# Reordering of the feed-forward weight split against the second-matrix split, and an earlier schedule for the post-attention layer norm and its transposes

A Trainium2 kernel in raw Bass, reviewed for correctness before it was run.

## The reference

~~~python
import math
import jax, jax.numpy as jnp
from jax import lax
import numpy as np
D_MODEL = 1024
BATCH = 1
SEQ = 1024
DEPTH = 1
CHUNK = 64
Q_BLOCK = 128
A_HEADS = 8
A_HEAD_DIM = 64
B_Q_HEADS = 16
B_KV_HEADS = 2
B_GROUP = B_Q_HEADS // B_KV_HEADS
B_HEAD_DIM = 64
WINDOW = 128
WINDOW_CHUNKS = WINDOW // CHUNK
NUM_BUCKETS = 32
MAX_DISTANCE = 128
TOTAL_HEADS = A_HEADS + B_Q_HEADS
D_FF = 4 * D_MODEL
DEEPNORM_ALPHA = (2 * DEPTH) ** 0.25
DEEPNORM_BETA = (8 * DEPTH) ** -0.25
LN_EPS = 1e-5
NEG_INF = -1e30
A_QK_WIDTH = A_HEADS * 2 * A_HEAD_DIM
A_V_WIDTH = A_HEADS * 2 * A_HEAD_DIM
B_Q_WIDTH = B_Q_HEADS * B_HEAD_DIM
B_KV_WIDTH = B_KV_HEADS * B_HEAD_DIM
IN_WIDTH = 2 * A_QK_WIDTH + A_V_WIDTH + B_Q_WIDTH + 2 * B_KV_WIDTH + 2 * D_MODEL
kernel_name = 'hybrid_diffattn_swa_sink_gated_deepnorm'
def _split_points():
    sizes = (A_QK_WIDTH, A_QK_WIDTH, A_V_WIDTH, B_Q_WIDTH, B_KV_WIDTH, B_KV_WIDTH, D_MODEL, D_MODEL)
    pts, acc = [], 0
    for s in sizes[:-1]:
        acc += s
        pts.append(acc)
    return pts
def layer_norm(x, g, b):
    xf = x.astype(jnp.float32)
    mu = jnp.mean(xf, axis=-1, keepdims=True)
    var = jnp.mean(jnp.square(xf - mu), axis=-1, keepdims=True)
    y = (xf - mu) * lax.rsqrt(var + LN_EPS) * g.astype(jnp.float32) + b.astype(jnp.float32)
    return y.astype(x.dtype)
def t5_bucket(rel):
    half = NUM_BUCKETS // 2
    max_exact = half // 2
    sign = jnp.where(rel > 0, half, 0)
    n = jnp.abs(rel)
    nf = jnp.maximum(n, 1).astype(jnp.float32)
    large = max_exact + (jnp.log(nf / max_exact) / math.log(MAX_DISTANCE / max_exact) * (half - max_exact)).astype(jnp.int32)
    large = jnp.minimum(large, half - 1)
    return sign + jnp.where(n < max_exact, n, large)
def diff_attention(q, k, v, bias_table, lam, subln_g, lambda_init):
    bsz, s_len = q.shape[0], q.shape[1]
    nblk = s_len // Q_BLOCK
    scale = A_HEAD_DIM ** -0.5
    kpos = jnp.arange(s_len)
    kchunk = kpos // CHUNK
    vf = v.astype(jnp.float32)
    tbl = bias_table.astype(jnp.float32)
    def block(i):
        qb = lax.dynamic_slice_in_dim(q, i * Q_BLOCK, Q_BLOCK, axis=1)
        qpos = i * Q_BLOCK + jnp.arange(Q_BLOCK)
        bias = jnp.transpose(tbl[t5_bucket(kpos[None, :] - qpos[:, None])], (2, 0, 1))
        mask = kchunk[None, :] <= (qpos // CHUNK)[:, None]
        s = jnp.einsum('bqhmd,bkhmd->bhmqk', qb, k).astype(jnp.float32) * scale + bias[None, :, None]
        s = jnp.where(mask, s, NEG_INF)
        p = jax.nn.softmax(s, axis=-1)
        attn = p[:, :, 0] - lam * p[:, :, 1]
        return jnp.einsum('bhqk,bkhe->bqhe', attn, vf)
    o = lax.map(block, jnp.arange(nblk))
    o = jnp.moveaxis(o, 0, 1).reshape(bsz, s_len, A_HEADS, 2 * A_HEAD_DIM)
    o = o * lax.rsqrt(jnp.mean(jnp.square(o), axis=-1, keepdims=True) + LN_EPS) * subln_g.astype(jnp.float32)
    o = o * (1.0 - lambda_init)
    return o.reshape(bsz, s_len, A_HEADS * 2 * A_HEAD_DIM).astype(q.dtype)
def window_attention(q, k, v, bias_table, sinks):
    bsz, s_len = q.shape[0], q.shape[1]
    nblk = s_len // Q_BLOCK
    scale = B_HEAD_DIM ** -0.5
    def band(t):
        tp = jnp.pad(t, ((0, 0), (Q_BLOCK, 0), (0, 0), (0, 0)))
        tb = tp.reshape(bsz, nblk + 1, Q_BLOCK, B_KV_HEADS, B_HEAD_DIM)
        return jnp.concatenate([tb[:, :-1], tb[:, 1:]], axis=2)
    kb, vb = band(k), band(v)
    qb = q.reshape(bsz, nblk, Q_BLOCK, B_KV_HEADS, B_GROUP, B_HEAD_DIM)
    qi = jnp.arange(Q_BLOCK)
    kj = jnp.arange(2 * Q_BLOCK) - Q_BLOCK
    bias = bias_table.astype(jnp.float32)[t5_bucket(kj[None, :] - qi[:, None])]
    bias = bias.reshape(Q_BLOCK, 2 * Q_BLOCK, B_KV_HEADS, B_GROUP).transpose(2, 3, 0, 1)
    qc = qi // CHUNK
    kc = jnp.floor_divide(kj, CHUNK)
    local = (kc[None, :] <= qc[:, None]) & (qc[:, None] - kc[None, :] < WINDOW_CHUNKS)
    valid = (jnp.arange(nblk)[:, None] * Q_BLOCK + kj[None, :]) >= 0
    mask = local[None] & valid[:, None, :]
    s = jnp.einsum('bnqgrd,bnkgd->bngrqk', qb, kb).astype(jnp.float32) * scale + bias
    s = jnp.where(mask[None, :, None, None], s, NEG_INF)
    sink = sinks.astype(jnp.float32).reshape(B_KV_HEADS, B_GROUP)[None, None, :, :, None, None]
    m = jnp.maximum(jnp.max(s, axis=-1, keepdims=True), sink)
    e = jnp.exp(s - m)
    p = e / (jnp.sum(e, axis=-1, keepdims=True) + jnp.exp(sink - m))
    o = jnp.einsum('bngrqk,bnkgd->bnqgrd', p, vb.astype(jnp.float32))
    return o.reshape(bsz, s_len, B_Q_WIDTH).astype(q.dtype)
def setup_inputs(seed: int = 0) -> dict:
    key = jax.random.key(seed)
    ks = jax.random.split(key, 24)
    nrm = jax.random.normal
    f_in = D_MODEL ** -0.5
    col_scale = jnp.concatenate([
        jnp.ones((2 * A_QK_WIDTH,)), jnp.full((A_V_WIDTH,), DEEPNORM_BETA),
        jnp.ones((B_Q_WIDTH + B_KV_WIDTH,)), jnp.full((B_KV_WIDTH,), DEEPNORM_BETA),
        jnp.ones((2 * D_MODEL,))]) * f_in
    return {
        'x': nrm(ks[0], (BATCH, SEQ, D_MODEL)),
        'ln_in_g': 1.0 + 0.02 * nrm(ks[1], (D_MODEL,)),
        'ln_in_b': 0.02 * nrm(ks[2], (D_MODEL,)),
        'rel_bias': 0.5 * nrm(ks[3], (NUM_BUCKETS, TOTAL_HEADS)),
        'w_in': nrm(ks[4], (DEPTH, D_MODEL, IN_WIDTH)) * col_scale,
        'lambda_q1': 0.1 * nrm(ks[5], (DEPTH, A_HEAD_DIM)),
        'lambda_k1': 0.1 * nrm(ks[6], (DEPTH, A_HEAD_DIM)),
        'lambda_q2': 0.1 * nrm(ks[7], (DEPTH, A_HEAD_DIM)),
        'lambda_k2': 0.1 * nrm(ks[8], (DEPTH, A_HEAD_DIM)),
        'subln_g': 1.0 + 0.02 * nrm(ks[9], (DEPTH, 2 * A_HEAD_DIM)),
        'sinks': 0.5 * nrm(ks[10], (DEPTH, B_Q_HEADS)),
        'w_branch_a': nrm(ks[11], (DEPTH, A_V_WIDTH, D_MODEL)) * (DEEPNORM_BETA * A_V_WIDTH ** -0.5),
        'w_branch_b': nrm(ks[12], (DEPTH, B_Q_WIDTH, D_MODEL)) * (DEEPNORM_BETA * B_Q_WIDTH ** -0.5),
        'w_out': nrm(ks[13], (DEPTH, D_MODEL, D_MODEL)) * (DEEPNORM_BETA * f_in),
        'ln1_g': 1.0 + 0.02 * nrm(ks[14], (DEPTH, D_MODEL)),
        'ln1_b': 0.02 * nrm(ks[15], (DEPTH, D_MODEL)),
        'w_ff1': nrm(ks[16], (DEPTH, D_MODEL, D_FF)) * (DEEPNORM_BETA * f_in),
        'w_ff2': nrm(ks[17], (DEPTH, D_FF, D_MODEL)) * (DEEPNORM_BETA * D_FF ** -0.5),
        'ln2_g': 1.0 + 0.02 * nrm(ks[18], (DEPTH, D_MODEL)),
        'ln2_b': 0.02 * nrm(ks[19], (DEPTH, D_MODEL)),
    }
def reference(x, ln_in_g, ln_in_b, rel_bias, w_in, lambda_q1, lambda_k1, lambda_q2, lambda_k2, subln_g, sinks, w_branch_a, w_branch_b, w_out, ln1_g, ln1_b, w_ff1, w_ff2, ln2_g, ln2_b):
    bsz, s_len, _ = x.shape
    pts = _split_points()
    h = layer_norm(x, ln_in_g, ln_in_b)
    for l in range(DEPTH):
        lambda_init = 0.8 - 0.6 * math.exp(-0.3 * l)
        proj = h @ w_in[l]
        qa, ka, va, qb, kb, vb, ga, gb = jnp.split(proj, pts, axis=-1)
        lam = (jnp.exp(jnp.sum(lambda_q1[l].astype(jnp.float32) * lambda_k1[l].astype(jnp.float32)))
               - jnp.exp(jnp.sum(lambda_q2[l].astype(jnp.float32) * lambda_k2[l].astype(jnp.float32)))
               + lambda_init)
        ya = diff_attention(
            qa.reshape(bsz, s_len, A_HEADS, 2, A_HEAD_DIM),
            ka.reshape(bsz, s_len, A_HEADS, 2, A_HEAD_DIM),
            va.reshape(bsz, s_len, A_HEADS, 2 * A_HEAD_DIM),
            rel_bias[:, :A_HEADS], lam, subln_g[l], lambda_init)
        yb = window_attention(
            qb.reshape(bsz, s_len, B_KV_HEADS, B_GROUP, B_HEAD_DIM),
            kb.reshape(bsz, s_len, B_KV_HEADS, B_HEAD_DIM),
            vb.reshape(bsz, s_len, B_KV_HEADS, B_HEAD_DIM),
            rel_bias[:, A_HEADS:], sinks[l])
        merged = jax.nn.sigmoid(ga) * (ya @ w_branch_a[l]) + jax.nn.sigmoid(gb) * (yb @ w_branch_b[l])
        h = layer_norm(DEEPNORM_ALPHA * h + merged @ w_out[l], ln1_g[l], ln1_b[l])
        u = jnp.square(jax.nn.relu(h @ w_ff1[l]))
        h = layer_norm(DEEPNORM_ALPHA * h + u @ w_ff2[l], ln2_g[l], ln2_b[l])
    return h
_drawn_inputs = setup_inputs
def setup_inputs(seed=0):
    import zlib
    import numpy as np
    out = dict(_drawn_inputs(seed))
    spreads = {}
    factors = {'lambda_q1': 200.0,
     'lambda_k1': 5.041,
     'lambda_q2': 7.362,
     'lambda_k2': 8.0,
     'subln_g': 26.971,
     'sinks': 200.0,
     'w_branch_b': 14.882,
     'ln1_g': 7.881,
     'ln1_b': 7.885,
     'ln2_g': 24.738,
     'ln2_b': 24.024}
    for name, (base, spread) in spreads.items():
        noise = np.random.default_rng([zlib.crc32(name.encode()), seed]).standard_normal(out[name].shape)
        drawn = base * np.exp(spread * noise) if base else spread * noise
        out[name] = __import__('jax').numpy.asarray(drawn.astype(out[name].dtype))
    for name, factor in factors.items():
        out[name] = (out[name] * factor).astype(out[name].dtype)
    return out
~~~

## The kernel before

This version passed the check below.

Parts that the change does not touch are left out, as marked.

~~~python
import math
from contextlib import ExitStack
import numpy as np
import concourse.bass as bass
from concourse import mybir
F32 = mybir.dt.float32
F32R = mybir.dt.float32r
ALU = mybir.AluOpType
ACT = mybir.ActivationFunctionType
P = 128
SEQ = 1024
DM = 1024
KT = DM // P
NT = SEQ // P
HALF = 512
CHUNK = 64
HD = 64
A_HEADS = 8
B_HEADS = 16
B_PAIRS = B_HEADS // 2
BUCKETS = 32
D_FF = 4 * DM
FF_STEPS = D_FF // (2 * P)
ALPHA = 2.0 ** 0.25
EPS = 1e-5
MASKED = -1e30
LAMBDA_INIT = 0.2
SCALE = HD ** -0.5
LINE = 384
NEAR = 255
Q_A, K_A, V_A, Q_B, K_B, V_B, G_A, G_B = 0, 1024, 2048, 3072, 4096, 4224, 4352, 5376
TILES = ([(k, h) for h in range(A_HEADS) for k in ("qa", "ka", "va")]
# ... lines 33 to 35 left out
TILE = {t: n for n, t in enumerate(TILES)}
FF0 = TILE[("ff", 0)]
FREED_BY_ACT = ("va", "vb", "ga", "gb")
WO_POOL = (2, 4, 6)
# ... lines 40 to 43 left out
MLP_FREED = freed(False, 2 * FF0 - 1)
BATCHES = []
# ... lines 46 to 59 left out
BATCH = {b: n for n, b in enumerate(BATCHES)}
SCORES = [("a", h, i, m, c) for h in range(A_HEADS) for i in range(NT) for c in range(1 + i // 4) for m in range(2)]
SCORES += [("b", j, s, m, 0) for j in range(B_PAIRS) for s in range(NT // 2) for m in range(2)]
SCORE = {s: n for n, s in enumerate(SCORES)}
HALVES = [2, 1, 1, 1, 1, 2, 2, 2]
def program(nc, x, ln_in_g, ln_in_b, rel_bias, w_in, lambda_q1, lambda_k1, lambda_q2, lambda_k2, subln_g, sinks,
            w_branch_a, w_branch_b, w_out, ln1_g, ln1_b, w_ff1, w_ff2, ln2_g, ln2_b, bucket_onehot, identity, out):
    h_spill = nc.dram_tensor("h_spill", (SEQ, DM), F32, kind="Internal").ap()
    o_spill = nc.dram_tensor("o_spill", (SEQ, DM), F32, kind="Internal").ap()
    mix_spill = nc.dram_tensor("mix_spill", (KT, P, SEQ), F32, kind="Internal").ap()
    bias_line = nc.dram_tensor("bias_line", (A_HEADS + B_HEADS, LINE), F32, kind="Internal").ap()
    bias_rows = nc.dram_tensor("bias_rows", (A_HEADS + B_HEADS, P, LINE), F32, kind="Internal").ap()
    with ExitStack() as ctx:
        def sb(name, shape, dt=F32):
            return ctx.enter_context(nc.sbuf_tensor(name, shape, dt))
        def sem(name):
            return ctx.enter_context(nc.semaphore(name))
# ... lines 77 to 129 left out
        banks = [ctx.enter_context(nc.psum_tensor(f"bank{i}", [P, HALF], F32)) for i in range(8)]
        GEMM, SC, TR, PV = banks[0:2], banks[2:5], banks[5:7], banks[7]
        RING = [banks[2], banks[3], banks[4], banks[7]]
# ... lines 133 to 260 left out
        def _(sp):
# ... lines 262 to 284 left out
            for g in range(3):
                sp.dma_start(bias_rows[8 * g:8 * g + 8],
                             bass.AP(bias_line.tensor, 8 * g * LINE, [[LINE, 8], [0, P], [1, LINE]])).then_inc(rows_dram[g], 16)
            def skewed(head, first, n):
                return bass.AP(bias_rows.tensor, head * P * LINE + NEAR + first, [[LINE - 1, P], [1, n]])
# ... lines 290 to 301 left out
            for n in range(2, FF0):
                kind, i = TILES[n]
                load_weights(n)
                if n == 2:
                    sp.wait_ge(rows_dram[0], 16)
                    load_bias_a(0)
                    for t in range(NT):
                        sp.wait_ge(ln_done, t + 1)
                        sp.dma_start(h_spill[t * P:(t + 1) * P, :], res[:, t, :]).then_inc(spilled, 16)
                if kind == "qa" and i >= 1:
# ... lines 312 to 334 left out
                if kind == "ma" and i == KT - 1:
                    load_weights(n + 1)
                    for t in range(NT):
                        if t < 4:
                            sp.wait_ge(mixed, 2 * (t + 5))
                        else:
                            sp.wait_ge(*wo_split(t - 4))
                        sp.dma_start(mix[:, t % 4, :], w_out[0, t * P:(t + 1) * P, :]).then_inc(wo_loaded[t], 16)
                        if t == 3:
                            load_residual(0)
                    for t in range(1, NT):
                        load_residual(t)
                    for n in (KT - 2, KT - 1):
                        sp.wait_ge(*wo_split(n))
                    sp.dma_start(ln_late[0], row(ln1_g)).then_inc(late_loaded, 16)
                    sp.dma_start(ln_late[1], row(ln1_b)).then_inc(late_loaded, 16)
            ff1 = w_ff1[0].rearrange("(t p) c -> p t c", p=P)
            ff2 = w_ff2[0].rearrange("(n p) c -> p n c", p=P)
            def load_step(s, tiles=2):
                row_tile, col = s * 2, [s * (2 * P) + (n + 1) * P for n in range(tiles)]
                if not isinstance(s, int):
                    row_tile, col = sp.snap(row_tile), [sp.snap(c) for c in col]
                if not isinstance(s, int) or s:
                    sp.wait_ge(w2_lo, s)
                sp.dma_start(w2_raw, ff2[:, bass.ds(row_tile, 2), :]).then_inc(w2_loaded, 16)
                for n in range(tiles):
                    sp.wait_ge(w_lo_done, s * 2 + (FF0 + n + 1))
                    for g in range(2):
                        sp.dma_start(w_raw[:, g * 4:g * 4 + 4, :], ff1[:, g * 4:g * 4 + 4, bass.ds(col[n], P)]).then_inc(raw_loaded, 16)
            load_step(0)
            sp.wait_ge(ln_done, 2 * NT)
            sp.dma_start(ln_late[0], row(ln2_g)).then_inc(late_loaded, 16)
            sp.dma_start(ln_late[1], row(ln2_b)).then_inc(late_loaded, 16)
            with sp.Fori(1, FF_STEPS - 1) as s:
                load_step(s)
            load_step(FF_STEPS - 1, tiles=1)
            for t in range(NT):
                sp.wait_ge(ln_done, 2 * NT + t + 1)
                sp.dma_start(out[0, t * P:(t + 1) * P, :], res[:, t, :]).then_inc(stored, 16)
            sp.wait_ge(stored, 16 * NT)
            sp.wait_ge(spilled, 16 * NT)
            sp.wait_ge(line_dram, 16)
            for c in range(4):
                sp.wait_ge(mix_stored[c], 32)
        @block.tensor
        def _(pe):
            def three(bank, lhs, rhs, start, stop):
                pe.matmul(bank, lhs[0], rhs[0], start=start, stop=False)
                pe.matmul(bank, lhs[0], rhs[1], start=False, stop=False)
                return pe.matmul(bank, lhs[1], rhs[0], start=False, stop=stop)
            def group(n, half, kts=range(KT)):
                g = 2 * n + half
                if kts[0] == 0:
                    pe.wait_ge(w_lo_done, n + 1)
                    if g >= 2:
                        act = TILES[(g - 2) // 2][0] in FREED_BY_ACT
                        pe.wait_ge(freed_act if act else freed_dve, freed(act, g - 2))
                right = y if TILES[n][0] in ("ma", "mb") else hT
                for t in kts:
                    mm = three(GEMM[g % 2][:, :], [a[:, n % 2, t, :] for a in w],
                               [a[:, t, half * HALF:(half + 1) * HALF] for a in right], t == 0, t == KT - 1)
                if kts[-1] == KT - 1:
                    mm.then_inc(gemm_done, 1)
            def transposes(batch):
                n = BATCH[batch]
                if n >= 2:
                    pe.wait_ge(tr_lo, n - 1)
                for at, src in probs_tiles(batch):
                    mm = pe.transpose(TR[n % 2][:, at * P:(at + 1) * P], src, ident[:, :])
                mm.then_inc(tr_done, 1)
            def scores(kind, h, i, c, pieces):
                units = [SCORE[(kind, h, i, m, c)] for m in range(2)]
                if units[1] >= 3:
                    pe.wait_ge(scores_read, units[1] - 2)
                for queries, keys, at in pieces:
                    for left, right in ((0, 0), (0, 1), (1, 0)):
                        for m in range(2):
                            rows = slice(m * HD, (m + 1) * HD)
                            mm = pe.matmul(SC[units[m] % 3][:, at:at + keys.stop - keys.start], q[left][rows, h % 2, queries],
                                           k[right][rows, h % 2 if kind == "a" else 0, keys], start=not (left or right), stop=left == 1)
                            if left == 1 and at == pieces[-1][2]:
                                mm.then_inc(scores_done, 1)
            pe.wait_ge(table_loaded, 3 * 16)
            pe.matmul(GEMM[0][0:A_HEADS + B_HEADS, 0:LINE], table, onehot, start=True, stop=True).then_inc(line_done, 1)
            for t in range(NT):
                pe.wait_ge(ln_done, t + 1)
                for b in range(2):
                    transposes(("h0", t, b))
# ... lines 423 to 432 left out
            def attend_a(h, i):
# ... lines 434 to 437 left out
                for t in range(i + 1):
                    pe.matmul(PV[:, 0:2 * P], pT[0][:, t, :], v_a[:, t, :, :], start=t == 0, stop=False)
                    mm = pe.matmul(PV[:, 0:P], pT[1][:, t, :], v_a[:, t, 0, :], start=False, stop=t == i)
                mm.then_inc(pv_done, 1)
            for h in range(A_HEADS):
                at = 0
# ... lines 444 to 473 left out
            def attend_b(j, s):
# ... lines 475 to 477 left out
                for b in range(2):
                    for m in range(2):
# ... lines 480 to 483 left out
                        for rows, t, slot in terms:
                            first, last = slot == terms[0][2], slot == terms[-1][2]
                            pe.matmul(PV[:, at:at + P], pT[0][rows, slot, :], v_b[rows, t, m, :, :], start=first, stop=False)
                            mm = pe.matmul(PV[:, at:at + HD], pT[1][rows, slot, :], v_b[rows, t, m, 0, :], start=False, stop=last)
                mm.then_inc(pv_done, 1)
            for j in range(B_PAIRS):
                for s in range(NT // 2):
# ... lines 491 to 510 left out
                    else:
                        pe.wait_ge(y_rows, c + 1)
                    for b in range(2):
                        transposes(("y" + kind, c, b))
                    for half in range(2):
                        if (kind, c) != ("b", 0):
                            group(TILE[("g" + kind, c)], half)
                pe.wait_ge(tr_lo, BATCH[("y" + kind, NT - 1, 1)] + 1)
                for c in range(KT):
                    for half in range(2):
                        group(TILE[("m" + kind, c)], half)
            for n in range(KT):
                pe.wait_ge(merged_lo, 2 * n + 2)
                pe.wait_ge(*wo_split(n))
                for g in range(4):
                    t, half = g // 2, g % 2
                    mm = three(RING[g][:, :], [a[:, n, t * P:(t + 1) * P] for a in hT],
                               [a[:, n, half * HALF:(half + 1) * HALF] for a in y], n == 0, n == KT - 1)
                    if n == KT - 1:
                        mm.then_inc(ring_done, 1)
            ring = 4
            for t in range(2, NT + 1):
                if t < NT:
                    for half in range(2):
                        pe.wait_ge(ring_read, ring - 3)
                        for n in range(KT):
                            mm = three(RING[ring % 4][:, :], [a[:, n, t * P:(t + 1) * P] for a in hT],
                                       [a[:, n, half * HALF:(half + 1) * HALF] for a in y], n == 0, n == KT - 1)
                        mm.then_inc(ring_done, 1)
                        ring += 1
                pe.wait_ge(ln_done, NT + t - 1)
                for b in range(2):
                    transposes(("h1", t - 2, b))
            def hidden(s, n, half):
                pe.wait_ge(w_lo_done, s * 2 + (FF0 + n + 1))
                pe.wait_ge(freed_dve, s * 4 + (MLP_FREED + 2 * n + half - 1))
                for t in range(KT):
                    mm = three(GEMM[half][:, :], [a[:, n, t, :] for a in w],
                               [a[:, t, half * HALF:(half + 1) * HALF] for a in hT], t == 0, t == KT - 1)
                mm.then_inc(gemm_done, 1)
            def result(s, slot):
                pe.wait_ge(u_lo, s * 4)
                pe.wait_ge(w2_lo, s)
                for g in range(2 * NT):
                    t, half = g // 2, g % 2
                    pe.wait_ge(ring_read, s * 2 * NT + (g - 3))
                    for n in range(2):
                        mm = three(RING[g % 4][:, :], [a[:, slot, n, t * P:(t + 1) * P] for a in u],
                                   [a[:, slot, n, half * HALF:(half + 1) * HALF] for a in w2], n == 0, n == 1)
                    mm.then_inc(ring_done, 1)
            for n in range(2):
                for half in range(2):
                    if n == 0 and half == 1:
                        pe.wait_ge(ln_done, 2 * NT)
                        for b in range(2):
                            transposes(("h1", NT - 1, b))
                    if n == 0:
                        pe.wait_ge(tr_lo, BATCH[("h1", 4 * half + 3, 1)] + 1)
                    hidden(0, n, half)
            def pe_step(s, slot):
# ... lines 571 to 580 left out
        def _(act):
            splits = [0]
            def split_weights(upto):
                while splits[0] <= min(upto, len(TILES) - 1):
                    n = splits[0]
                    act.wait_ge(raw_loaded, 32 * (n + 1))
                    if n >= 2:
                        act.wait_ge(gemm_done, 2 * (n - 1))
                    act.activation(w[0][:, n % 2], w_raw[:, :, :], ACT.Copy).then_inc(w_hi_done, 1)
                    splits[0] += 1
            def batch_hi(batch, scale=1.0):
                act.wait_ge(tr_done, BATCH[batch] + 1)
                for dst, src in batch_views(batch, 0):
                    ins = act.activation(dst, src, ACT.Copy, scale=scale)
                ins.then_inc(tr_hi, 1)
            def group_hi(n, half):
# ... lines 597 to 601 left out
                if kind in ("qa", "qb"):
                    act.activation(q[0][:, h % 2, cols], src, ACT.Copy, scale=SCALE).then_inc(qk_hi, 1)
                elif kind in ("ka", "kb"):
                    act.activation(k[0][:, h % 2, cols], src, ACT.Copy).then_inc(qk_hi, 1)
                elif kind in ("va", "vb"):
                    act.activation(vT[:, cols], src, ACT.Copy).then_inc(freed_act, 1)
                else:
                    act.activation(res[:, h, cols], src, ACT.Sigmoid).then_inc(freed_act, 1)
# ... lines 610 to 624 left out
            for t in range(NT):
                root(t, t)
                if t == 0:
                    act.wait_ge(line_done, 1)
                    act.activation(line_sb, GEMM[0][0:A_HEADS + B_HEADS, 0:LINE], ACT.Copy).then_inc(line_sb_done, 1)
                if t in (5, 7):
                    split_weights(t // 6)
# ... lines 632 to 648 left out
            def out_rows(n, h, i):
                act.wait_ge(pv_read, n + 1)
                act.wait_ge(inv_ready, n + 1)
                if n >= 4:
                    act.wait_ge(o_stored[n % 4], 16 * (n // 4))
                act.activation(o_rows[:, n % 4, :], o_sum[:, n % 2, 0:P], ACT.Copy, scale=inv[:, i % 2, 0:1]).then_inc(o_scaled, 1)
                if n >= 1:
                    act.wait_ge(sq_done, n)
# ... lines 657 to 692 left out
            for j in range(B_PAIRS):
                for s in range(NT // 2):
                    prev = prev_a(j, s, NT // 2)
                    slot = s % 2
                    if prev[0] >= 0:
                        for b in range(2):
                            batch_hi(("pb",) + prev + (b,))
                    act.wait_ge(max_ready, A_HEADS * NT + j * NT // 2 + s + 1)
                    for b in range(2):
                        first = CHUNK if s or b else P
                        for m in range(2):
                            e = act.activation(s_b[:, slot, b, m, first:], s_b[:, slot, b, m, first:], ACT.Exp,
# ... lines 705 to 712 left out
            for b in range(2):
                batch_hi(("pb", B_PAIRS - 1, NT // 2 - 1, b))
            def out_hi(n):
                act.wait_ge(wo_loaded[n], 16)
                act.activation(y[0][:, n, :], mix[:, n % 4, :], ACT.Copy).then_inc(wo_hi, 1)
            act.wait_ge(sq_done, A_HEADS * NT)
            act.activation(sq_sum[:, :, :], sq_sum[:, :, :], ACT.Sqrt, bias=eps, scale=1.0 / P).then_inc(y_norm, 1)
            for kind in ("b", "a"):
                for c in range(KT):
                    for b in range(2):
                        batch_hi(("y" + kind, c, b), sub_g if kind == "a" else 1.0)
                    split_weights(TILE[("g" + kind, c)] + 1)
                    act.wait_ge(tr_lo, BATCH[("y" + kind, c, 1)] + 1)
                    for half in range(2):
                        group_hi(TILE[("g" + kind, c)], half)
                for c in range(KT):
                    split_weights(TILE[("m" + kind, c)] + 1)
                    if kind == "a":
                        for half in range(2):
                            if c == KT - 1 and half:
                                act.wait_ge(gemm_done, 2 * TILE[("ma", KT - 1)] + 2)
                                out_hi(0)
                            act.wait_ge(mixed, 2 * c + half + 1)
                            cols = slice(half * HALF, (half + 1) * HALF)
                            act.activation(hT[0][:, c, cols], res[:, c, cols], ACT.Copy).then_inc(merged_hi, 1)
            for n in range(1, KT):
                out_hi(n)
            for t in range(NT):
                deviation(NT + t)
                if t >= 1:
                    for b in range(2):
                        batch_hi(("h1", t - 1, b))
            for b in range(2):
                batch_hi(("h1", NT - 1, b))
            def act_step(s, slot, split=(0, 1)):
                act.wait_ge(ring_done, max(s, 1) * 2 * NT if isinstance(s, int) else s * 2 * NT)
                act.wait_ge(w2_loaded, s * 16 + 16)
                act.activation(w2[0][:, slot], w2_raw, ACT.Copy).then_inc(w2_hi, 1)
                for n in range(2):
                    if n in split:
                        act.wait_ge(gemm_done, s * 4 + 2 * (FF0 + n))
                        act.wait_ge(raw_loaded, s * 64 + 32 * (FF0 + n + 2))
                        act.activation(w[0][:, 1 - n], w_raw[:, :, :], ACT.Copy).then_inc(w_hi_done, 1)
                    for half in range(2):
                        act.wait_ge(u_full_done, s * 4 + (2 * n + half + 1))
                        cols = slice(half * HALF, (half + 1) * HALF)
                        act.activation(u[0][:, slot, n, cols], u_full[:, n, cols], ACT.Copy).then_inc(u_hi, 1)
            act_step(0, 0)
            act_step(1, 1)
            with act.Fori(1, FF_STEPS // 2 - 1) as pair:
                for slot in range(2):
                    act_step(pair * 2 + slot, slot)
            act_step(FF_STEPS - 2, 0)
            act_step(FF_STEPS - 1, 1, split=(0,))
            for t in range(NT):
                centre_last(t)
        @block.gpsimd
        def _(pool):
            splits = [0]
            def split_weights(upto):
                while splits[0] <= min(upto, len(TILES) - 1):
                    n = splits[0]
                    pool.wait_ge(w_hi_done, n + 1)
                    pool.tensor_tensor(w[1][:, n % 2], w_raw[:, :, :], w[0][:, n % 2].bitcast(F32), ALU.subtract).then_inc(w_lo_done, 1)
                    splits[0] += 1
            def gain(g, t):
                pool.tensor_tensor(res[:, t, :], res[:, t, :], g, ALU.mult).then_inc(ln_gain, 1)
            def bias_a_rest(h):
                slot = h % 2
                pool.wait_ge(bias_loaded[slot], 16 * (h // 2 + 1))
                pool.tensor_copy(bias_a[:, slot, 0:SEQ - 2 * P], bias_a[:, slot, SEQ - 2 * P:SEQ - 2 * P + 1].broadcast_to([P, SEQ - 2 * P])).then_inc(bias_ready, 1)
            pool.memset(eps, EPS).then_inc(eps_ready, 1)
            pool.wait_ge(ln_in_loaded, 32)
            for t in range(NT):
                pool.wait_ge(ln_centred, t + 1)
                gain(ln_in[0], t)
                if t == 5:
                    split_weights(0)
            split_weights(1)
            for n in range(2, TILE[("gb", 1)] + 1):
                split_weights(n)
                kind, i = TILES[n]
                if kind == "qa" and i >= 1 or n == 2:
                    bias_a_rest(i)
                j = n - TILE[("qb", 0)] - 2
                if n == TILE[("qb", 1)]:
                    pool.wait_ge(probs_ready, A_HEADS * NT)
                    pool.wait_ge(tr_done, BATCH[("pa", A_HEADS - 1, NT - 1, 1)] + 1)
                    pool.memset(s_b[:, :, :, :, 0:CHUNK], 0.0).then_inc(sb_zero, 1)
                if j >= 0:
                    for s in range(NT // 2):
                        o = j * NT // 2 + s
                        pool.wait_ge(pv_read, A_HEADS * NT + o + 1)
                        pool.wait_ge(inv_ready, A_HEADS * NT + o + 1)
                        pool.tensor_tensor(res[:, 2 * s:2 * s + 2, j * P:(j + 1) * P].rearrange("p b (m e) -> p b m e", m=2),
                                           o_sum[:, o % 2, :].rearrange("p (b m e) -> p b m e", b=2, m=2),
                                           inv4[:, o % 2, :].rearrange("p (b m) -> p b m", b=2).unsqueeze(3).broadcast_to([P, 2, 2, HD]),
                                           ALU.mult).then_inc(o_scaled, 1)
            for n in range(TILE[("gb", 2)], TILE[("ff", 0)] + 1):
                split_weights(n)
            for n in WO_POOL:
                pool.wait_ge(wo_hi, n + 1)
                pool.tensor_tensor(y[1][:, n, :], mix[:, n % 4, :], y[0][:, n, :].bitcast(F32), ALU.subtract).then_inc(wo_lo[0], 1)
            def pool_step(s, slot, split=(0, 1)):
                pool.wait_ge(w2_hi, s + 1)
                pool.tensor_tensor(w2[1][:, slot], w2_raw, w2[0][:, slot].bitcast(F32), ALU.subtract).then_inc(w2_lo, 1)
                for n in range(2):
                    if n in split:
                        pool.wait_ge(w_hi_done, s * 2 + (FF0 + n + 2))
                        pool.tensor_tensor(w[1][:, 1 - n], w_raw[:, :, :], w[0][:, 1 - n].bitcast(F32), ALU.subtract).then_inc(w_lo_done, 1)
                    for half in range(2):
                        pool.wait_ge(u_hi, s * 4 + (2 * n + half + 1))
                        cols = slice(half * HALF, (half + 1) * HALF)
                        pool.tensor_tensor(u[1][:, slot, n, cols], u_full[:, n, cols], u[0][:, slot, n, cols].bitcast(F32),
                                           ALU.subtract).then_inc(u_lo, 1)
            pool_step(0, 0)
            pool_step(1, 1)
            with pool.Fori(1, FF_STEPS // 2 - 1) as pair:
                for slot in range(2):
                    pool_step(pair * 2 + slot, slot)
            pool_step(FF_STEPS - 2, 0)
            pool_step(FF_STEPS - 1, 1, split=(0,))
            pool.wait_ge(late_loaded, 64)
            for t in range(NT):
                pool.wait_ge(std_done, 2 * NT + t + 1)
                gain(ln_late[0], t)
        @block.vector
        def _(dve):
            ticks = [0]
            def link(ins):
                ticks[0] += 1
                ins.then_inc(dve_chain, 1)
                dve.wait_ge(dve_chain, ticks[0])
            def batch_lo(batch, scale=None):
                dve.wait_ge(tr_hi, BATCH[batch] + 1)
                for (dst, src), (hi, _) in zip(batch_views(batch, 1), batch_views(batch, 0)):
                    if scale is None:
                        ins = dve.tensor_tensor(dst, src, hi.bitcast(F32), ALU.subtract)
                    else:
                        ins = dve.scalar_tensor_tensor(dst, src, scale, hi.bitcast(F32), ALU.mult, ALU.subtract)
                ins.then_inc(tr_lo, 1)
            def qk_lo(n, half):
                kind, h = TILES[n]
                g = 2 * n + half
                dve.wait_ge(qk_hi, count_of(("qa", "ka", "kb", "qb"), g))
                cols = slice(half * HALF, (half + 1) * HALF)
                src = GEMM[g % 2][:, :]
                dst = q if kind in ("qa", "qb") else k
                hi = dst[0][:, h % 2, cols].bitcast(F32)
                dve.scalar_tensor_tensor(dst[1][:, h % 2, cols], src, SCALE if dst is q else 1.0, hi, ALU.mult, ALU.subtract).then_inc(freed_dve, 1)
            def moments(n, t):
                s = n % 4
                for half in range(2):
                    ins = dve.bn_stats(stats[:, 6 * half:6 * half + 6], res[:, t, half * HALF:(half + 1) * HALF])
                link(ins)
                link(dve.bn_aggr(mean_var[:, 2 * s:2 * s + 2], stats))
                dve.tensor_scalar(neg_mean[:, s:s + 1], mean_var[:, 2 * s:2 * s + 1], -1.0, None, ALU.mult).then_inc(var_ready, 1)
            def norm(n, t, shift):
                s = n % 4
                if NT <= n < 2 * NT:
                    dve.wait_ge(var_ready, n + 1)
                    dve.scalar_tensor_tensor(res[:, t, :], res[:, t, :], neg_mean[:, s:s + 1], ln_late[0], ALU.add, ALU.mult).then_inc(ln_gain, 1)
                dve.wait_ge(std_done, n + 1)
                link(dve.reciprocal(rstd[:, s:s + 1], std[:, s:s + 1]))
                dve.wait_ge(ln_gain, n + 1)
                dve.scalar_tensor_tensor(res[:, t, :], res[:, t, :], rstd[:, s:s + 1], shift, ALU.mult, ALU.add).then_inc(ln_done, 1)
            for t in range(NT + 2):
                if t < NT:
# ... lines 881 to 921 left out
            for h in range(A_HEADS):
# ... lines 923 to 925 left out
                for i in range(NT):
# ... lines 927 to 933 left out
                    for c in range(chunks):
                        for m in range(2):
# ... lines 936 to 939 left out
                            dve.tensor_tensor_reduce(out=s_a[:, slot, m, lo:hi], in0=SC[n % 3][:, 0:hi - lo],
                                                     in1=bias_a[:, h % 2, off + lo:off + hi], scale=1.0, scalar=MASKED,
                                                     op0=ALU.add, op1=ALU.max, accum_out=mx[:, slot, m, c:c + 1]).then_inc(scores_read, 1)
                    dve.wait_ge(scores_read, SCORE[("a", h, i, 1, chunks - 1)] + 1)
                    if chunks == 2:
# ... lines 945 to 972 left out
            for j in range(B_PAIRS):
# ... lines 974 to 976 left out
                for s in range(NT // 2):
# ... lines 978 to 1002 left out
                    link(dve.tensor_tensor(sums4[:, slot, :], sums4[:, slot, :], esink4[:, slot, :], ALU.add))
                    dve.wait_ge(o_scaled, A_HEADS * NT + max(step - 1, 0))
                    dve.reciprocal(inv4[:, slot, :], sums4[:, slot, :]).then_inc(inv_ready, 1)
                    if j + 1 < B_PAIRS and s % 2:
# ... lines 1007 to 1017 left out
            def merged_low(n):
                c, cols = n // 2, slice(n % 2 * HALF, (n % 2 + 1) * HALF)
                dve.wait_ge(merged_hi, n + 1)
                dve.tensor_tensor(hT[1][:, c, cols], res[:, c, cols], hT[0][:, c, cols].bitcast(F32), ALU.subtract).then_inc(merged_lo, 1)
            def over_norms(c):
                dve.wait_ge(o_loaded[c], 16)
# ... lines 1024 to 1029 left out
            for c in range(KT):
                for b in range(2):
                    batch_lo(("yb", c, b))
            dve.wait_ge(freed_act, freed(True, 2 * TILE[("gb", KT - 1)] + 1))
            for c in range(KT):
# ... lines 1035 to 1040 left out
            for c in range(KT):
                if c >= 2:
                    over_norms(c)
                if c >= 1:
                    for b in range(2):
                        batch_lo(("ya", c - 1, b), sub_g)
            for b in range(2):
                batch_lo(("ya", KT - 1, b), sub_g)
            dve.wait_ge(freed_act, freed(True, 2 * TILE[("ga", KT - 1)] + 1))
            for c in range(KT):
                for half in range(2):
                    cols = slice(half * HALF, (half + 1) * HALF)
                    if half == 0:
                        dve.wait_ge(mix_loaded[c % 4], 16 * (c // 4 + 1))
                    gated("ma", c, half, res)
                    dve.wait_ge(freed_dve, freed(False, 2 * TILE[("ma", c)] + half))
                    dve.tensor_tensor(res[:, c, cols], res[:, c, cols], mix[:, c % 4, cols], ALU.add).then_inc(mixed, 1)
                    if c or half:
                        merged_low(2 * c + half - 1)
            for n in range(KT):
                if n not in WO_POOL:
                    dve.wait_ge(wo_hi, n + 1)
                    dve.tensor_tensor(y[1][:, n, :], mix[:, n % 4, :], y[0][:, n, :].bitcast(F32), ALU.subtract).then_inc(wo_lo[1], 1)
                if n == 0:
                    merged_low(2 * KT - 1)
            ring = 0
            for t in range(NT):
                dve.wait_ge(res_loaded[t], 16)
                for half in range(2):
                    cols = slice(half * HALF, (half + 1) * HALF)
                    dve.wait_ge(ring_done, ring + 1)
                    dve.scalar_tensor_tensor(res[:, t, cols], res[:, t, cols], ALPHA, RING[ring % 4][:, :], ALU.mult, ALU.add).then_inc(ring_read, 1)
                    ring += 1
                dve.wait_ge(ring_read, ring)
                moments(NT + t, t)
                if t == 1:
                    dve.wait_ge(late_loaded, 32)
                if t >= 1:
                    norm(NT + t - 1, t - 1, ln_late[1])
                if t >= 2:
                    for b in range(2):
                        batch_lo(("h1", t - 2, b))
            norm(2 * NT - 1, NT - 1, ln_late[1])
            for t in (NT - 2, NT - 1):
                for b in range(2):
                    batch_lo(("h1", t, b))
            def square(s, n, half):
                cols = slice(half * HALF, (half + 1) * HALF)
                k = 2 * n + half
                dve.wait_ge(gemm_done, s * 4 + (2 * FF0 + k + 1))
                if not isinstance(s, int) or s:
                    dve.wait_ge(u_lo, s * 4 + (k - 3))
                dve.tensor_scalar(u_full[:, n, cols], GEMM[half][:, :], 0.0, None, ALU.max).then_inc(freed_dve, 1)
                dve.wait_ge(freed_dve, s * 4 + (MLP_FREED + k + 1))
                dve.tensor_tensor(u_full[:, n, cols], u_full[:, n, cols], u_full[:, n, cols], ALU.mult).then_inc(u_full_done, 1)
            def dve_step(s):
                for n in range(2):
                    for half in range(2):
                        square(s, n, half)
                for g in range(2 * NT):
                    t, cols = g // 2, slice(g % 2 * HALF, (g % 2 + 1) * HALF)
                    dve.wait_ge(ring_done, s * 2 * NT + (g + 1))
                    if isinstance(s, int) and s == 1:
                        ins = dve.scalar_tensor_tensor(res[:, t, cols], res[:, t, cols], ALPHA, RING[g % 4][:, :], ALU.mult, ALU.add)
                    else:
                        ins = dve.tensor_tensor(res[:, t, cols], res[:, t, cols], RING[g % 4][:, :], ALU.add)
                    ins.then_inc(ring_read, 1)
            for n in range(2):
                for half in range(2):
# ... lines 1110 to 1114 left out
            for t in range(NT + 2):
                if t < NT:
                    for half in range(2):
                        cols, g = slice(half * HALF, (half + 1) * HALF), 2 * t + half
                        dve.wait_ge(ring_done, 2 * NT * FF_STEPS + g + 1)
                        dve.tensor_tensor_reduce(out=res[:, t, cols], in0=res[:, t, cols], in1=RING[g % 4][:, :], scale=1.0, scalar=0.0,
                                                 op0=ALU.add, op1=ALU.add, accum_out=stats[:, half:half + 1]).then_inc(ring_read, 1)
                    dve.wait_ge(ring_read, 2 * NT * FF_STEPS + 2 * t + 2)
                    link(dve.tensor_tensor(stats[:, 2:3], stats[:, 0:1], stats[:, 1:2], ALU.add))
                    dve.tensor_scalar(neg_mean[:, t % 4:t % 4 + 1], stats[:, 2:3], -1.0 / DM, None, ALU.mult).then_inc(mean_ready, 1)
                if t == 2:
                    dve.wait_ge(late_loaded, 64)
                if t >= 2:
                    norm(2 * NT + t - 2, t - 2, ln_late[1])
_INS = ['x', 'ln_in_g', 'ln_in_b', 'rel_bias', 'w_in', 'lambda_q1', 'lambda_k1', 'lambda_q2', 'lambda_k2', 'subln_g',
        'sinks', 'w_branch_a', 'w_branch_b', 'w_out', 'ln1_g', 'ln1_b', 'w_ff1', 'w_ff2', 'ln2_g', 'ln2_b']
# ... lines 1131 to 1138 left out
def kernel(**inputs):
# ... lines 1140 to 1146 left out
    for name in _INS + list(constants):
        a = _np.ascontiguousarray(inputs[name] if name in inputs else constants[name])
        arrays[f"in_{name}_dram"] = a
        args.append(nc.dram_tensor(f"in_{name}_dram", a.shape, _mybir.dt.from_np(a.dtype), kind="ExternalInput").ap())
    args.append(nc.dram_tensor("out_0_dram", (1, SEQ, DM), _mybir.dt.float32, kind="ExternalOutput").ap())
# ... lines 1152 to 1155 left out
~~~

## The change

Two waits are taken off the critical path. In each feed-forward step, the load and the high/low split of the next `w_ff1` tile now come before those of the `w_ff2` rows, so ScalarE and GpSimd can prepare `w` while TensorE is still in the previous `result`. After the output projection, each row tile is normalised as soon as its own moments are known rather than one tile later. Its `h1` transposes and their low copies move one tile earlier to match, with tiles 0 and 1 handled together at `t == 2`.

~~~diff
--- before.py
+++ after.py
@@ -353,15 +353,16 @@
             def load_step(s, tiles=2):
                 row_tile, col = s * 2, [s * (2 * P) + (n + 1) * P for n in range(tiles)]
                 if not isinstance(s, int):
                     row_tile, col = sp.snap(row_tile), [sp.snap(c) for c in col]
-                if not isinstance(s, int) or s:
-                    sp.wait_ge(w2_lo, s)
-                sp.dma_start(w2_raw, ff2[:, bass.ds(row_tile, 2), :]).then_inc(w2_loaded, 16)
                 for n in range(tiles):
                     sp.wait_ge(w_lo_done, s * 2 + (FF0 + n + 1))
                     for g in range(2):
                         sp.dma_start(w_raw[:, g * 4:g * 4 + 4, :], ff1[:, g * 4:g * 4 + 4, bass.ds(col[n], P)]).then_inc(raw_loaded, 16)
+                    if n == 0:
+                        if not isinstance(s, int) or s:
+                            sp.wait_ge(w2_lo, s)
+                        sp.dma_start(w2_raw, ff2[:, bass.ds(row_tile, 2), :]).then_inc(w2_loaded, 16)
             load_step(0)
             sp.wait_ge(ln_done, 2 * NT)
             sp.dma_start(ln_late[0], row(ln2_g)).then_inc(late_loaded, 16)
             sp.dma_start(ln_late[1], row(ln2_b)).then_inc(late_loaded, 16)
@@ -528,20 +529,20 @@
                                [a[:, n, half * HALF:(half + 1) * HALF] for a in y], n == 0, n == KT - 1)
                     if n == KT - 1:
                         mm.then_inc(ring_done, 1)
             ring = 4
-            for t in range(2, NT + 1):
-                if t < NT:
-                    for half in range(2):
-                        pe.wait_ge(ring_read, ring - 3)
-                        for n in range(KT):
-                            mm = three(RING[ring % 4][:, :], [a[:, n, t * P:(t + 1) * P] for a in hT],
-                                       [a[:, n, half * HALF:(half + 1) * HALF] for a in y], n == 0, n == KT - 1)
-                        mm.then_inc(ring_done, 1)
-                        ring += 1
-                pe.wait_ge(ln_done, NT + t - 1)
-                for b in range(2):
-                    transposes(("h1", t - 2, b))
+            for t in range(2, NT):
+                for half in range(2):
+                    pe.wait_ge(ring_read, ring - 3)
+                    for n in range(KT):
+                        mm = three(RING[ring % 4][:, :], [a[:, n, t * P:(t + 1) * P] for a in hT],
+                                   [a[:, n, half * HALF:(half + 1) * HALF] for a in y], n == 0, n == KT - 1)
+                    mm.then_inc(ring_done, 1)
+                    ring += 1
+                for before in ((0, 1) if t == 2 else (t - 1,)):
+                    pe.wait_ge(ln_done, NT + before + 1)
+                    for b in range(2):
+                        transposes(("h1", before, b))
             def hidden(s, n, half):
                 pe.wait_ge(w_lo_done, s * 2 + (FF0 + n + 1))
                 pe.wait_ge(freed_dve, s * 4 + (MLP_FREED + 2 * n + half - 1))
                 for t in range(KT):
@@ -738,22 +739,23 @@
             for n in range(1, KT):
                 out_hi(n)
             for t in range(NT):
                 deviation(NT + t)
-                if t >= 1:
+                for before in (() if t < 2 else (0, 1) if t == 2 else (t - 1,)):
                     for b in range(2):
-                        batch_hi(("h1", t - 1, b))
+                        batch_hi(("h1", before, b))
             for b in range(2):
                 batch_hi(("h1", NT - 1, b))
             def act_step(s, slot, split=(0, 1)):
-                act.wait_ge(ring_done, max(s, 1) * 2 * NT if isinstance(s, int) else s * 2 * NT)
-                act.wait_ge(w2_loaded, s * 16 + 16)
-                act.activation(w2[0][:, slot], w2_raw, ACT.Copy).then_inc(w2_hi, 1)
                 for n in range(2):
                     if n in split:
                         act.wait_ge(gemm_done, s * 4 + 2 * (FF0 + n))
                         act.wait_ge(raw_loaded, s * 64 + 32 * (FF0 + n + 2))
                         act.activation(w[0][:, 1 - n], w_raw[:, :, :], ACT.Copy).then_inc(w_hi_done, 1)
+                    if n == 0:
+                        act.wait_ge(ring_done, max(s, 1) * 2 * NT if isinstance(s, int) else s * 2 * NT)
+                        act.wait_ge(w2_loaded, s * 16 + 16)
+                        act.activation(w2[0][:, slot], w2_raw, ACT.Copy).then_inc(w2_hi, 1)
                     for half in range(2):
                         act.wait_ge(u_full_done, s * 4 + (2 * n + half + 1))
                         cols = slice(half * HALF, (half + 1) * HALF)
                         act.activation(u[0][:, slot, n, cols], u_full[:, n, cols], ACT.Copy).then_inc(u_hi, 1)
@@ -813,14 +815,15 @@
             for n in WO_POOL:
                 pool.wait_ge(wo_hi, n + 1)
                 pool.tensor_tensor(y[1][:, n, :], mix[:, n % 4, :], y[0][:, n, :].bitcast(F32), ALU.subtract).then_inc(wo_lo[0], 1)
             def pool_step(s, slot, split=(0, 1)):
-                pool.wait_ge(w2_hi, s + 1)
-                pool.tensor_tensor(w2[1][:, slot], w2_raw, w2[0][:, slot].bitcast(F32), ALU.subtract).then_inc(w2_lo, 1)
                 for n in range(2):
                     if n in split:
                         pool.wait_ge(w_hi_done, s * 2 + (FF0 + n + 2))
                         pool.tensor_tensor(w[1][:, 1 - n], w_raw[:, :, :], w[0][:, 1 - n].bitcast(F32), ALU.subtract).then_inc(w_lo_done, 1)
+                    if n == 0:
+                        pool.wait_ge(w2_hi, s + 1)
+                        pool.tensor_tensor(w2[1][:, slot], w2_raw, w2[0][:, slot].bitcast(F32), ALU.subtract).then_inc(w2_lo, 1)
                     for half in range(2):
                         pool.wait_ge(u_hi, s * 4 + (2 * n + half + 1))
                         cols = slice(half * HALF, (half + 1) * HALF)
                         pool.tensor_tensor(u[1][:, slot, n, cols], u_full[:, n, cols], u[0][:, slot, n, cols].bitcast(F32),
@@ -1072,19 +1075,16 @@
                     dve.scalar_tensor_tensor(res[:, t, cols], res[:, t, cols], ALPHA, RING[ring % 4][:, :], ALU.mult, ALU.add).then_inc(ring_read, 1)
                     ring += 1
                 dve.wait_ge(ring_read, ring)
                 moments(NT + t, t)
-                if t == 1:
+                if t == 0:
                     dve.wait_ge(late_loaded, 32)
-                if t >= 1:
-                    norm(NT + t - 1, t - 1, ln_late[1])
-                if t >= 2:
+                norm(NT + t, t, ln_late[1])
+                for before in (() if t < 2 else (0, 1) if t == 2 else (t - 1,)):
                     for b in range(2):
-                        batch_lo(("h1", t - 2, b))
-            norm(2 * NT - 1, NT - 1, ln_late[1])
-            for t in (NT - 2, NT - 1):
-                for b in range(2):
-                    batch_lo(("h1", t, b))
+                        batch_lo(("h1", before, b))
+            for b in range(2):
+                batch_lo(("h1", NT - 1, b))
             def square(s, n, half):
                 cols = slice(half * HALF, (half + 1) * HALF)
                 k = 2 * n + half
                 dve.wait_ge(gemm_done, s * 4 + (2 * FF0 + k + 1))
~~~

## The check

The check is the build for the chip, then a run in the instruction-level simulator with its race detector on. The run must end, and the outputs must be finite and agree with the reference within bounds. The ways it can end:

A. it passes
B. a data race: two accesses to the same memory (SBUF, PSUM or DRAM) that nothing orders, a PSUM bank conflict among them
C. a semaphore race: a wait that different increments can meet, or an increment or clear that is not ordered with a wait and can change what the wait sees
D. deadlock or hang: instructions wait on each other for ever, whether the build finds the cycle, the simulator stops, or the run times out
E. NaN or inf turns up in an output or on the way
F. wrong values: finite, but they differ from the reference by more than the check allows
G. a read of memory that was never written or still holds another tile's data, or an access out of bounds
H. the build refuses the kernel: no space, an operand or instruction that the hardware rules do not allow, or a check of the builder such as low-precision accumulation
I. the chip stops the program with an error

## The review, before the run

**Split of `w`, now ahead of the `ring_done` wait (least trusted).** ScalarE used to write `w[0][:, 1 - n]` only after `ring_done` reached `s * 2 * NT`.
- At n=0 the write goes to slot 1 for tile FF0+2s+1. The previous occupant is tile FF0+2s-1, read by `hidden(s-1, 1, *)`.
- `act.wait_ge(gemm_done, s * 4 + 2 * (FF0 + n))` asks for 2·(FF0+2s), which is both halves of that tile. The write is covered without `ring_done`.
- GpSimd writes `w[1]` only after `w_hi_done`, so it inherits that order.
- GpSimd's earlier read of `w[0]` slot 1 finished before `hidden` could start, because `hidden` waits on `w_lo_done`.

**`w2` and `u` slots.** `result(s-1)` reads the slot that step s refills. The `ring_done` wait still precedes both the `w2[0]` write and the first `u[0]` write, because the `if n == 0` block stands before the `half` loop. GpSimd follows through `w2_hi` and `u_hi`. At s=0, `max(s, 1)` still waits for all 16 output-projection groups.

**`w_raw` and `w2_raw`.**
- `w_raw` is reloaded after `w_lo_done >= 2s+FF0+n+1`, which is GpSimd's last read of the previous tile.
- `w2_raw` is reloaded after `w2_lo >= s`.
- `raw_loaded` has at most one tile (32) outstanding. `w2_loaded` has one DMA (16) outstanding. Neither wait can be met by another transfer. The Trainium skill's page on DMA bandwidth and descriptors warns about transfers sharing a semaphore; both `raw_loaded` DMAs of a tile are awaited together.

**Cycle check for the step.**
- SP's n=1 load needs `pool_step(s)`'s first split, which needs `act_step(s)`'s first split. That needs `hidden(s-1)` and SP's n=0 load, both earlier.
- SP's inserted wait `w2_lo >= s` is met in `pool_step(s-1)`, before the n=1 split that SP's n=0 load already awaited.
- ScalarE's `w2` wait needs `result(s-1)`, whose own waits are on `pool_step(s-2)` and DVE draining the ring.
- The last step has `tiles=1` and `split=(0,)`, and n=0 still carries all the `w2` work. There are 16 increments of `w2_hi` and `w2_lo`, as before.
- The body of `pe_step` is not shown. DVE's order of four squares and then sixteen ring drains implies `hidden(s)` before `result(s)`.

**`h1` batches.** All three engines must visit them in one order.
- TensorE does 0,1 at t=2, then 2..6 at t=3..7, and 7 inside the first `hidden` group.
- ScalarE and DVE do 0,1 at t=2, then 2..6, and 7 after the loop. All 16 batches appear once.
- At t=2, TensorE's `("h1", 1, 0)` waits for `tr_lo` of `("h1", 0, 0)`. DVE reaches it after `norm(NT+2)`, which needs tile 2's residual load, `deviation(NT+2)` and the t=2 matmuls, issued before the transposes.
- At t=7, `ln_done >= NT+7` comes from `norm(NT+6)` in DVE's t=6 trip. Groups 14 and 15 need `ring_read` 11 and 12, which is t=5. No cycle.

**Immediate `norm`.** `neg_mean` is guarded by `dve.wait_ge(var_ready, n + 1)`, `std` by `std_done`, and `rstd` by `link`. The Trainium skill's page on VectorE perf modes says same-engine reads after writes need such a wait. The in-place `res` write follows linked `bn_stats` and `bn_aggr`. The four-deep slots are reused no sooner than before.

**`ln_late`.** The `late_loaded >= 32` wait moved to t=0, before the first `norm`. SP's loads need residual loads and `wo_split(6)` and `wo_split(7)`. DVE finishes its output-weight splits before the ring loop. The body of `load_residual` is hidden, but the `res` rows it overwrites are last read by `merged_low`, also earlier.

**`hT` overwrite and PSUM.** Tile `before` is rewritten only after TensorE has used its columns, since the transposes follow matmuls for all tiles up to t. TR, RING and GEMM are separate banks. Reuse of a TR bank still waits on `tr_lo`, with ScalarE then DVE ordered by `tr_hi`. That meets the bank-by-bank guarding stated on the skill's PSUM page.

**Numerics and operands.** No operand, shape or arithmetic changes. `row_tile` and `col` are still snapped before use.

Chances: A 93%, B 2%, C 1%, D 2%, E 0.5%, F 0.5%, G 0.5%, H 0.4%, I 0.1%.

Forecast: A.

## The result

The version passed the check.

## Which parts matter

Each of these was run through the same check:

- the change without its part at lines 357 to 359 (from `if not isinstance(s, int) or s:`) of the kernel before: failed with a data race ("RaceCondition: Single-core race (core 0) / WRITE(mix) without proper synchronization with prior op WRITE(mix) that updates w2_loaded to 16, but this WRITE only waited on w2_loaded >= 0. Both are SDMA packets (numbered per (queue, engine) ring, over the whole run, in the order their producers registered them): prior is packets on HWDGE queue of SP (qSPDynamicHW) engines 0,1,2,3,4,5,6,7,8,9,10,11,12,13,14,15 (#231 on engine 0); current is packets on HWDGE queue of SP (qSPDynamicHW) engines 0,1,2,3,4,5,6,7,8,9,10,11,12,13,14,15 (#234 on engine 0): same ring")
- the change without its part at lines 364 to 543 (from `load_step(0)`) of the kernel before: deadlocked ("DeadlockException: Deadlock detected! / simulate(): machine quiescent with 20 timeline(s) still parked — deadlock: /   core 0 I-10835: parked on SemWait { wait: SyncWait { sync_type: semaphore, id: 196, ant_name: Some("w2_loaded"), wait_mode: sem_ge_imm, wait_value: Some(16), wait_reg: None }, receive_overhead_ns: 8 }")
- the change without its part at lines 748 to 756 (from `act.wait_ge(ring_done, max(s, 1) * 2 * NT if isinstance(s, int) else s`) of the kernel before: passed the check

## Why

**One `w2_raw` load per step, in its new place.** SP now issues `sp.dma_start(w2_raw, ...)` inside `if n == 0:`, after the two `w_raw` loads. The old and new copies of that block must be swapped as a pair, and two runs show this.

- With the old copy kept at the top, each step loads `w2_raw` twice. At s=0 neither copy waits on `w2_lo`, because `if not isinstance(s, int) or s:` is false. The tool reported a race of two writes, the later of which "only waited on w2_loaded >= 0". Both were on the same ring, so queue order did not count as ordering.
- The other run left out the span at lines 364 to 543. The old copy was removed, the new one was not added, and TensorE kept its old loop. It deadlocked with a wait on `w2_loaded` for 16.
- The only printed wait on that semaphore is `act.wait_ge(w2_loaded, s * 16 + 16)`. 16 means s=0, so ScalarE stood in `act_step(0, 0)` after its n=0 split. Nothing held it in a cycle: the only increment had gone from SP's program.

For s >= 1, `sp.wait_ge(w2_lo, s)` keeps the load behind GpSimd's last read. The race text names the memory `mix`, so `w2_raw` appears to lie in it. For s=0, SP's earlier waits on `wo_split(KT - 2)` and `wo_split(KT - 1)` stand before the load. The body of `wo_split` is left out.

**The `w` split before `ring_done`.** ScalarE now writes slot 1 at n=0 without first waiting for `ring_done`. `act.wait_ge(gemm_done, s * 4 + 2 * (FF0 + n))` covers it: at n=0 it asks for 2·FF0 + 4s, every `hidden` group of earlier steps. At n=1 it asks for two more, both halves of `hidden(s, 0, ...)`, which read slot 0. It is not the sole cover. ScalarE has already waited for `u_full_done` of 4s at the end of the previous step (s >= 1), and of 4s + 2 before the n=1 split. DVE's `square` raises those counts after waiting for the same `gemm_done` counts, so a bound two lower would still leave these writes ordered there (not run).

**`w2` and `u` slots.** `result(s, ...)` waits for `u_lo` of 4s, so it works on step s-1's data. `ring_done` of 16s covers the 16 output-projection groups plus `result(1)` to `result(s-1)`, the last of which read the slot that step s refills. The `n == 0` block still precedes the first write of `u[0]`. Below the `half` loop, the `u[0]` writes would rest on `u_full_done` instead. If `dve_step` runs in step order, DVE raises that for step s >= 2 after `dve_step(s - 1)` has waited for `ring_done` of 16s (not run).

**ScalarE's order is a schedule choice.** With lines 748 to 756 left as before, ScalarE splits `w2` first, and the check passes. SP's `w2` load follows only the n=0 tile, which needs `w_lo_done` from the previous step. If SP issued it after the n=1 tile instead, ScalarE in the old order would wait on `w2_loaded` before its n=0 split. SP would then wait, before that load, on the `w_lo_done` which follows that split: a cycle (not run).

**Layer norm and transposes.** All three engines keep the batch order 0, 1, 2 to 7. ScalarE runs `deviation(NT + 2)` before its `batch_hi` calls, and DVE runs `norm(NT + 2)` before its `batch_lo` calls, so neither is held back by the other's transposes. At t=7 TensorE needs `ring_read` 11 and 12, which DVE reaches in its t=5 trip.

The deadlocked run paired the old TensorE loop with the new ScalarE and DVE loops. ScalarE still got past the last `batch_hi` to reach `act_step(0, 0)`. That run therefore shows the three loops need not move together to get that far.

**Not settled.** No run isolates GpSimd's reorder or DVE's immediate `norm`, and `deviation`, `batch_views` and most of `pe_step` are not printed. No run shows how much time is gained.

## On a chip

The pass does not show whether the moved splits and the earlier norm shorten the kernel, since no timing and no chip run is shown. In the code shown, the ordering traced above rests on semaphore waits and each engine's program order, not on lucky timing; beyond that, nothing shown speaks for the chip.

## The review in hindsight

The forecast was right. The deciding step was evaluating `act.wait_ge(gemm_done, s * 4 + 2 * (FF0 + n))` at n=0 and finding that it covers `hidden(s-1, 1, *)` without `ring_done`. Noting that the `n == 0` block still precedes the first `u[0]` write closed the other half.

The claim that "`w2_loaded` has one DMA (16) outstanding" is what the two failing runs turn on: two loads per step race, and none starves ScalarE.

One gap is real but small. The review ordered `w2_raw` only by `w2_lo >= s`, which is skipped at s=0, and did not ask whether the buffer shares memory. The race text names `mix`, so the first load also depends on the `wo_split` waits, which the review cited only for `ln_late`. The buffer's definition is left out above.

## What to carry to other kernels

When a DMA moves within a loop body, check that each trip issues it exactly once: a leftover copy can race with the new one even on the same ring, and a missing one starves its waiter. When work moves ahead of a wait, find the wait that still covers its destination and evaluate it with numbers for the first trip, a middle trip and the last. A part can be a pure schedule choice, as ScalarE's order was here, so test each engine's reorder separately.
